# A change to a kernel

A Trainium2 kernel in Tile. Each change is traced through the code before it is run; then its result is given, and at the end why.

## The inputs

From the reference program:

~~~python
D_MODEL = 1024
BATCH = 1
SEQ = 1024
DEPTH = 1
MIX_WIDTH = D_MODEL
RET_HEADS = 4
RET_DK = MIX_WIDTH // (2 * RET_HEADS)
RET_DV = MIX_WIDTH // (2 * RET_HEADS)
RET_WIDTH = RET_HEADS * RET_DV
RET_CHUNK = 128
DIFF_HEADS = 4
DIFF_DQK = MIX_WIDTH // (4 * DIFF_HEADS)
DIFF_DV = 2 * DIFF_DQK
DIFF_WIDTH = DIFF_HEADS * DIFF_DV
Q_BLOCK = 128
IN_SPLITS = [RET_HEADS * RET_DK, RET_HEADS * RET_DK, RET_WIDTH, RET_WIDTH,
             DIFF_HEADS * 2 * DIFF_DQK, DIFF_HEADS * 2 * DIFF_DQK, DIFF_WIDTH]
IN_COLS = sum(IN_SPLITS)
IN_OFFSETS = [int(o) for o in np.cumsum(IN_SPLITS)[:-1]]
PEER_HEADS = 8
PEER_TOPK = 16
N_KEYS = 128
N_EXPERTS = N_KEYS * N_KEYS
PEER_DQ = 256
PEER_TOKEN_BLOCK = 128
RMS_EPS = 1e-6
NEG_INF = -1e30
kernel_name = "hybrid_retnet_diffattn_peer"
_drawn_inputs = setup_inputs
def setup_inputs(seed: int = 0) -> dict:
    key = jax.random.key(seed)
    ks = jax.random.split(key, 13)
    f = jnp.float32
    x = jax.random.normal(ks[0], (BATCH, SEQ, D_MODEL), f)
    norm_mix_g = 1.0 + 0.02 * jax.random.normal(ks[1], (DEPTH, D_MODEL), f)
    w_in = jax.random.normal(ks[2], (DEPTH, D_MODEL, IN_COLS), f) * D_MODEL ** -0.5
    diff_lambda = 0.1 * jax.random.normal(ks[3], (DEPTH, 4, DIFF_DQK), f)
    diff_subln_g = 1.0 + 0.02 * jax.random.normal(ks[4], (DEPTH, DIFF_DV), f)
    w_out = jax.random.normal(ks[5], (DEPTH, MIX_WIDTH, D_MODEL), f) * MIX_WIDTH ** -0.5
    norm_ffn_g = 1.0 + 0.02 * jax.random.normal(ks[6], (DEPTH, D_MODEL), f)
    peer_wq = jax.random.normal(ks[7], (DEPTH, D_MODEL, PEER_HEADS * PEER_DQ), f) * D_MODEL ** -0.5
    peer_subkeys = jax.random.normal(ks[8], (DEPTH, PEER_HEADS, 2, N_KEYS, PEER_DQ // 2), f) * (PEER_DQ // 2) ** -0.5
    peer_u = jax.random.normal(ks[9], (DEPTH, N_EXPERTS, D_MODEL), f) * D_MODEL ** -0.5
    peer_v = jax.random.normal(ks[10], (DEPTH, N_EXPERTS, D_MODEL), f) * PEER_TOPK ** -0.5
    final_norm_g = 1.0 + 0.02 * jax.random.normal(ks[11], (D_MODEL,), f)
    return {"x": x, "norm_mix_g": norm_mix_g, "w_in": w_in, "diff_lambda": diff_lambda,
            "diff_subln_g": diff_subln_g, "w_out": w_out, "norm_ffn_g": norm_ffn_g,
            "peer_wq": peer_wq, "peer_subkeys": peer_subkeys, "peer_u": peer_u,
            "peer_v": peer_v, "final_norm_g": final_norm_g}
def setup_inputs(seed=0):
    import zlib
    import numpy as np
    out = dict(_drawn_inputs(seed))
    spreads = {}
    factors = {'diff_lambda': 7.069, 'diff_subln_g': 4.006, 'norm_ffn_g': 9.808, 'final_norm_g': 8.041}
    for name, (base, spread) in spreads.items():
        noise = np.random.default_rng([zlib.crc32(name.encode()), seed]).standard_normal(out[name].shape)
        drawn = base * np.exp(spread * noise) if base else spread * noise
        out[name] = __import__('jax').numpy.asarray(drawn.astype(out[name].dtype))
    for name, factor in factors.items():
        out[name] = (out[name] * factor).astype(out[name].dtype)
    return out
~~~

## The kernel

This version passes the check below. Parts that the changes do not touch are left out, as marked.

~~~python
import math
from contextlib import ExitStack
from itertools import chain, islice
from types import SimpleNamespace
import numpy as np
import concourse.bass as bass
import concourse.tile as tile
from concourse import mybir
from concourse._compat import with_exitstack
from concourse.masks import make_identity
F32 = mybir.dt.float32
F32R = mybir.dt.float32r
F16 = mybir.dt.float16
BF = mybir.dt.bfloat16
I32 = mybir.dt.int32
U32 = mybir.dt.uint32
AF = mybir.ActivationFunctionType
ALU = mybir.AluOpType
AX = mybir.AxisListType
P = 128
T = 1024
D = 1024
NT = T // P
DC = D // P
H = 4
PH = 8
K = 16
HK = PH * K
NK = 128
EPS = 1e-6
NEG = -1e30
LOW = -3.4e38
GS = 2.0 ** 15
GROUPS = [(0, 3, False), (3, 5, True)]
DT = [t for g0, nt, d in GROUPS if d for t in range(g0, g0 + nt)]
ST = [t for g0, nt, d in GROUPS if not d for t in range(g0, g0 + nt)]
ND, NS = len(DT), len(ST)
TB = ND * P
GC = 32
NGC = TB // GC
GPAD = 128
EG = 4
KEEP = 4
RAW = 4
UG = 4
SPILL = 44
PACE = (2, 1)
SLOW = 4
PER = 2
NC2 = 80
TC = {"schedule_with_timeline_sim": True}
def shape_constants():
    lg = np.log1p(-np.exp2(-5.0 - np.arange(H)))
    j = np.arange(P)
    it = np.where(j[None, None, :] >= j[None, :, None],
                  np.exp(-lg[:, None, None] * (j[None, :, None] + 1.0)), 0.0)
    c = {
        "intra": it.transpose(1, 0, 2).reshape(P, H * P),
        "cross": np.exp(lg[None, :] * (j[:, None] + 1.0)),
        "kdec": np.exp(lg[None, :] * (P - 1.0 - j[:, None])),
        "mask": np.where(j[None, :] > j[:, None], NEG, 0.0),
        "iok": np.broadcast_to(np.arange(K)[None, :], (P, K)),
        "iop": np.broadcast_to(np.repeat(np.arange(NK), 2)[None, :], (P, 2 * NK)),
    }
    off, parts, at = {}, [], 0
    for n, a in c.items():
        off[n] = (at, at + a.shape[1])
        at += a.shape[1]
        parts.append(a)
    big = np.concatenate(parts, axis=1).astype(np.float32)
    slopes = np.exp2(-8.0 * (np.arange(H) + 1.0) / H)
    al = np.zeros((3, H * P + T), np.float32)
    rel = np.arange(T) - (T - P)
    for h in range(H):
        al[0, h * P:(h + 1) * P] = -slopes[h] * j
        al[1:, h * P:(h + 1) * P] = slopes[h]
    al[0, H * P:] = 1.0
    al[1, H * P:] = 128.0 * np.floor(rel / 128.0)
    al[2, H * P:] = rel - 128.0 * np.floor(rel / 128.0)
    return big, off, al, [float(np.exp(g * P)) for g in lg]
BIG, OFF, ALB, CDEC = shape_constants()
@with_exitstack
def layer_kernel(ctx, tc, x, wt, wn, wo, wq, sk, ut, u, v, gmix, gffn, gfin, gsub, dlam, consts, alb, out):
    nc = tc.nc
    V, A, PE, G, SY = nc.vector, nc.scalar, nc.tensor, nc.gpsimd, nc.sync
# ... lines 86 to 89 left out
    dv_d = tc.dram_tile([NT, P, H * P], F32, name="dv_d")
    g_d = tc.dram_tile([NGC, P, NK * GC + GPAD], F32, name="g_d")
    cp = ctx.enter_context(tc.tile_pool(name="cp", bufs=1))
    ident = cp.tile([P, P], F32, name="ident")
    make_identity(nc, ident)
    identb = cp.tile([P, P], BF, name="identb")
    V.tensor_copy(identb, ident)
    iop = cp.tile([P, NK, 2], F16, name="iop")
    iok = cp.tile([P, K], F16, name="iok")
    one = cp.tile([P, 1, 1], U32, name="one")
    V.memset(one, 1)
    eps = cp.tile([P, 1], F32, name="eps")
    V.memset(eps, EPS)
    idxA = [cp.tile([P, HK], I32, name=f"idx{t}") for t in range(NS)]
    gA = [cp.tile([P, HK], F32, name=f"gA{t}") for t in range(NS)]
    S = cp.tile([P, H, P], F32, name="S")
    def rstd(pool, ms, n, name):
        r = pool.tile(list(ms.shape), F32, tag="rs_" + name, name="rs_" + name, bufs=2)
        A.activation(r, ms, AF.Sqrt, bias=eps, scale=1.0 / n)
        V.reciprocal(r, r)
        return r
    def front(m, pp, cst, g0, nt, dense, late):
        n = nt * P
        first, last = g0 == 0, g0 + nt == NT
        halves = [(0, n)] if n <= 512 else [(0, n // 2), (n // 2, n)]
        def bankA(name):
            return pp.tile([P, 2, 512], F32, tag="A", bufs=2, name=name)
        def bankB(name):
            return pp.tile([P, 512], F32, tag="B", bufs=2, name=name)
        def bankT(name):
            return pp.tile([P, 512], F32, tag="T", bufs=2, name=name)
        def big(shape, name, dt=F32):
            return m.tp.tile(shape, dt, tag="big", bufs=m.nbig, name=name)
        def chunk(src, shape):
            raw = wp.tile(shape, F32, tag="raw", bufs=RAW, name="wraw")
            SY.dma_start(raw, src)
            hi = wp.tile(shape, F32R, tag="uh", bufs=2, name="whi")
            A.activation(hi, raw, AF.Copy)
            lo = wp.tile(shape, F32R, tag="ul", bufs=2, name="wlo")
            V.tensor_sub(lo, raw, hi.bitcast(F32))
            return hi, lo
        def mm(ps, a, b, start, stop):
            PE.matmul(ps, a[0], b[0], start=start, stop=False)
            PE.matmul(ps, a[0], b[1], start=False, stop=False)
            PE.matmul(ps, a[1], b[0], start=False, stop=stop)
        def at(ops, *ix):
            return [o[ix] for o in ops]
        def proj_t(src, xs):
            w = chunk(src, [P, DC, P])
            res = []
            for a, b in halves:
                ps = bankT("psT")[:, :b - a]
                for dc in range(DC):
                    mm(ps, at(w, slice(None), dc), at(xs, slice(None), dc, slice(a, b)), dc == 0, dc == DC - 1)
                res.append((a, b, ps))
            return res
        def proj_n(srcs, xs, done):
            ps = []
            while len(ps) < nt:
                if nt - len(ps) == 1 and dense:
                    ps.append(bankT("psN1"))
                else:
                    two = bankA("psN2")
                    ps += [two[:, 0], two[:, 1]]
            for c, src in enumerate(srcs):
                w = chunk(src, [P, 2, 512])
                for t in range(nt):
                    for k in range(2):
                        dc = 2 * c + k
                        mm(ps[t], at(xs, slice(None), dc, slice(t * P, (t + 1) * P)), at(w, slice(None), k),
                           dc == 0, dc == DC - 1)
                if c < len(srcs) - 1:
                    yield
            for t in range(nt):
                done(t, ps[t])
            yield
        def split_t(src_of, name):
            th = m.hp.tile([P, DC, n], F32R, tag="hTh", name=name + "h")
            tl = m.hp.tile([P, DC, n], F32R, tag="hTl", name=name + "l")
            for t in range(nt):
                src = src_of(t)
                srcs = src if isinstance(src, tuple) else (src[:, :512], src[:, 512:])
                for q in range(2):
                    ps = bankB("psX").rearrange("p (c t) -> p c t", c=4)
                    for c in range(4):
                        PE.transpose(ps[:, c], srcs[q][:, c * P:(c + 1) * P], ident)
                    dst = th[:, 4 * q:4 * q + 4, t * P:(t + 1) * P]
                    A.activation(dst, ps, AF.Copy)
                    V.tensor_sub(tl[:, 4 * q:4 * q + 4, t * P:(t + 1) * P], ps, dst.bitcast(F32))
                yield
            return th, tl
        gm = big([P, D], "gmix")
        SY.dma_start(gm, gmix.to_broadcast([P, D]))
        def normed(t):
            ms = m.tp.tile([P, 1], F32, tag="ms", bufs=2, name="ms")
            xt = big([P, D], "xt")
            SY.dma_start(xt, x[g0 + t])
            jk = big([P, D], "jk", BF)
            A.activation(jk, xt, AF.Square, accum_out=ms)
            r = rstd(m.tp, ms, D, "x")
            V.scalar_tensor_tensor(xt, xt, r, gm, op0=ALU.mult, op1=ALU.mult)
            return xt
        hx = yield from split_t(normed, "h")
        rv = m.vp.tile([P, nt, 512], F32, tag="rv", name="rv")
        def put_dv(t, ps):
            dvt = big([P, 512], "dvt")
            A.activation(dvt, ps, AF.Copy)
            SY.dma_start(dv_d[g0 + t], dvt)
        yield from proj_n([wn[c] for c in range(4)], hx, lambda t, ps: A.activation(rv[:, t], ps, AF.Copy))
        yield from proj_n([wn[8 + c] for c in range(4)], hx, put_dv)
        yield "projected"
        fp = m.fp
        yd = fp.tile([P, nt, 512], F32, tag="yd", name="yd")
        msr = fp.tile([P, nt, H], F32, name="msr")
        msd = fp.tile([P, nt, H], F32, name="msd")
        def retention(h):
            qT = wp.tile([P, n], F32, tag="ga", bufs=2, name="qT")
            for a, b, ps in proj_t(wt[2 * h], hx):
                A.activation(qT[:, a:b], ps, AF.Copy)
            yield
            kT = fp.tile([P, n], F32, tag="kT", bufs=2, name="kT")
            for a, b, ps in proj_t(wt[2 * h + 1], hx):
                A.activation(kT[:, a:b], ps, AF.Copy, scale=P ** -0.5)
            yield
            for t in range(nt):
                tg = g0 + t
                sl = slice(t * P, (t + 1) * P)
                vt = rv[:, t, h * P:(h + 1) * P]
                pa = bankT("pa")
                PE.matmul(pa[:, :P], kT[:, sl], qT[:, sl], start=True, stop=True)
                am = fp.tile([P, P], F32, tag="at", bufs=2, name="am")
                V.tensor_mul(am, pa[:, :P], cst["intra"][:, h])
                if tg < NT - 1:
                    PE.transpose(pa[:, P:2 * P], kT[:, sl], ident)
                    kn = fp.tile([P, P], F32, tag="kn", bufs=2, name="kn")
                    A.activation(kn, pa[:, P:2 * P], AF.Copy, scale=cst["kdec"][:, h:h + 1])
                po = bankT("po")
                PE.matmul(po[:, :P], am, vt, start=True, stop=(tg == 0))
                if tg:
                    PE.matmul(po[:, :P], qT[:, sl], S[:, h], start=False, stop=True)
                if tg < NT - 1:
                    PE.matmul(po[:, P:2 * P], kn, vt, start=True, stop=True)
                    if tg:
                        V.scalar_tensor_tensor(S[:, h], S[:, h], CDEC[h], po[:, P:2 * P], op0=ALU.mult, op1=ALU.add)
                    else:
                        V.tensor_copy(S[:, h], po[:, P:2 * P])
                jk = fp.tile([P, P], BF, tag="jk", bufs=2, name="jk")
                A.activation(jk, po[:, :P], AF.Square, scale=cst["cross"][:, h:h + 1],
                             accum_out=msr[:, t, h:h + 1])
                A.activation(vt, po[:, :P], AF.Copy, scale=cst["cross"][:, h:h + 1])
                yield
        def attention(h):
            L = (g0 + nt) * P
            lo0 = g0 * P
            q2 = [fp.tile([P, n], F32R, tag=f"q2{m}", bufs=1, name=f"q2{m}") for m in range(2)]
            for a, b, ps in proj_t(wt[8 + 2 * h], hx):
                for m in range(2):
                    own, oth = slice(64 * m, 64 * m + 64), slice(64 - 64 * m, 128 - 64 * m)
                    A.activation(q2[m][own, a:b], ps[own], AF.Copy, scale=0.125)
                    V.scalar_tensor_tensor(q2[m][oth, a:b], ps[own], 0.125, q2[m][own, a:b].bitcast(F32),
                                           op0=ALU.mult, op1=ALU.subtract)
            yield
            kd2 = fp.tile([P, 2, L], F32R, tag="R", name="kd")
            kd = [kd2[:, m] for m in range(2)]
            kl = fp.tile([P, L], F32R, tag="kl", name="kl")
            if not first:
                for m, tl in enumerate(kd + [kl]):
                    G.dma_start(tl[:, :lo0], kd_d[h, m][:, :lo0])
            dvh = fp.tile([P, g0 + nt, P], F32, tag="dvh", bufs=1, name="dvh")
            SY.dma_start(dvh, dv_d[:g0 + nt, :, h * P:(h + 1) * P].rearrange("t p c -> p t c"))
            for a, b, ps in proj_t(wt[8 + 2 * h + 1], hx):
                sl = slice(lo0 + a, lo0 + b)
                for m in range(2):
# ... lines 263 to 266 left out
            if not last:
                for m, tl in enumerate(kd + [kl]):
                    SY.dma_start(kd_d[h, m][:, lo0:L], tl[:, lo0:].bitcast(F32))
            yield
            for t in range(nt):
                tg = g0 + t
                Lq = (tg + 1) * P
                e, Z = [], fp.tile([P, 4], F32, tag="Z", bufs=2, name="Z")
                for m in range(2):
                    pr = slice(m * 64, (m + 1) * 64)
                    ps = bankA("psS")
                    ql = slice(t * P, (t + 1) * P)
                    for b in range((Lq + 511) // 512):
# ... lines 280 to 286 left out
                        if diag:
                            PE.matmul(o[:, c1 - c0 - P:], identb, cst["mask"], start=False, stop=True)
                    flat = ps.rearrange("p a b -> p (a b)")[:, :Lq]
                    V.tensor_reduce(Z[:, 2 + m:3 + m], flat, axis=AX.X, op=ALU.max, negate=True)
                    em = big([P, Lq], f"e{m}")
                    A.activation(em, flat, AF.Exp, bias=Z[:, 2 + m:3 + m], accum_out=Z[:, m:m + 1])
                    e.append(em)
                rz = fp.tile([P, 3], F32, tag="rz", bufs=2, name="rz")
                V.reciprocal(rz[:, :2], Z[:, :2])
                V.tensor_scalar(rz[:, 2:3], rz[:, 1:2], Z[:, 0:1], cst["nlam"], op0=ALU.mult, op1=ALU.mult)
                V.scalar_tensor_tensor(e[0], e[1], rz[:, 2:3], e[0], op0=ALU.mult, op1=ALU.add)
# ... lines 298 to 305 left out
                for b in range(tg + 1):
                    PE.matmul(po[:, :P], aT[:, b], dvh[:, b], start=(b == 0), stop=(b == tg))
                jk = fp.tile([P, P], BF, tag="jk", bufs=2, name="jk")
                A.activation(jk, po[:, :P], AF.Square, scale=rz[:, 0:1], accum_out=msd[:, t, h:h + 1])
                A.activation(yd[:, t, h * P:(h + 1) * P], po[:, :P], AF.Copy, scale=rz[:, 0:1])
                yield
        yield from retention(0)
        for h in range(H):
            yield from weave(attention(h), retention(h + 1) if h < H - 1 else iter(()))
        rg = fp.tile([P, nt, 512], F32, tag="R", name="rg")
# ... lines 316 to 327 left out
        x2 = [p.tile([P, nt, 512], F32, tag=tg, name="x2" + tg) for p, tg in ((m.vp, "rv"), (fp, "R"))]
# ... lines 329 to 335 left out
        def normed2(t):
            ms = fp.tile([P, 2], F32, tag="ms2", bufs=2, name="ms2")
# ... lines 338 to 340 left out
            mt = fp.tile([P, 1], F32, tag="ms", bufs=2, name="mt")
# ... lines 342 to 350 left out
        nx = yield from split_t(normed2, "n")
        late.nx = nx
        yield "routing"
        tv = fp.tile([P, nt, PH, 2, K], F32, tag="yd", name="tv")
        ti = fp.tile([P, nt, PH, 2, K], U32, tag="R", name="ti")
        for hp in range(2 * PH):
            h = hp // 2
            qT = wp.tile([P, n], F32, tag="ga", bufs=2, name="pqT")
            for a, b, ps in proj_t(wq[hp], nx):
                A.activation(qT[:, a:b], ps, AF.Copy)
            skt = fp.tile([P, NK], F32, tag="skt", bufs=1, name="skt")
            SY.dma_start(skt, sk[hp])
            sc = fp.tile([P, nt, NK], F32, tag="kT", bufs=2, name="sc")
# ... lines 364 to 378 left out
            if hp % 2:
                V.tensor_copy(late.tf[:, :nt, h], ti[:, :, h])
                cd = fp.tile([P, nt, NC2], F32, tag="kl", name="cd")
# ... lines 382 to 393 left out
    class Routed:
        def __init__(self, rp, nt, sfx):
            self.tf = rp.tile([P, nt, PH, 2, K], F16, name="tf" + sfx)
            self.cv = rp.tile([P, nt, PH, K], F32, name="cv" + sfx)
            self.ci = rp.tile([P, nt, PH, K], U32, name="ci" + sfx)
    def decode(rp, late, t, eqs=("eq", 1), tmp="tmp"):
        tmps = rp.tile([P, 8, PH, K], U32, tag=tmp, bufs=1, name="tmps")
        row, col, sh, up = (tmps[:, i] for i in range(4))
        shf, ce = tmps[:, 4].bitcast(F32), tmps[:, 5].bitcast(F32)
        V.tensor_single_scalar(row, late.ci[:, t], 4, op=ALU.logical_shift_right)
        V.tensor_single_scalar(col, late.ci[:, t], K - 1, op=ALU.bitwise_and)
        V.tensor_scalar(shf, row, 1.0, -1.0, op0=ALU.max, op1=ALU.mult)
        V.tensor_scalar_add(sh, shf, 5.0)
        V.tensor_tensor(up, col, sh, op=ALU.logical_shift_right)
        V.tensor_tensor(row, one.to_broadcast([P, PH, K]), row, op=ALU.logical_shift_left)
        V.tensor_single_scalar(row, row, 1, op=ALU.logical_shift_right)
        c2 = rp.tile([P, 2, PH * K, 2], F16, tag="c2", bufs=1, name="c2")
        def two(a):
            return a.rearrange("p h k -> p (h k)")[:, :, None].to_broadcast([P, PH * K, 2])
        V.tensor_tensor(c2[:, 0], two(row), two(up), op=ALU.add)
        V.tensor_tensor(up, up, sh, op=ALU.logical_shift_left)
        V.tensor_tensor(c2[:, 1], two(col), two(up), op=ALU.subtract)
        ij = []
        for p in range(2):
            eq = rp.tile([P, PH, K, K], F16, tag=eqs[0], bufs=eqs[1], name="eq")
            V.tensor_tensor(eq.rearrange("p h k (a b) -> p (h k) a b", b=2),
                            iok.rearrange("p (a b) -> p a b", b=2)[:, None].to_broadcast([P, PH * K, K // 2, 2]),
                            c2[:, p, :, None].to_broadcast([P, PH * K, K // 2, 2]), op=ALU.is_equal)
            V.tensor_tensor(eq, eq, late.tf[:, t, :, p, None, :].to_broadcast([P, PH, K, K]), op=ALU.mult)
            w = K // 2
            while w > 1:
                V.tensor_add(eq[:, :, :, :w], eq[:, :, :, :w], eq[:, :, :, w:2 * w])
                w //= 2
            iF = tmps[:, 6 + p].bitcast(F32)
            V.tensor_add(iF, eq[:, :, :, 0], eq[:, :, :, 1])
            ij.append(iF)
        V.tensor_sub(ce, late.cv[:, t], late.cv[:, t, :, 0:1].to_broadcast([P, PH, K]))
        A.activation(ce, ce, AF.Exp)
        zs = rp.tile([P, PH], F32, tag="zs", bufs=1, name="zs")
        V.tensor_reduce(zs, ce, axis=AX.X, op=ALU.add)
        V.reciprocal(zs, zs)
        return ij[0], ij[1], ce, zs[:, :, None].to_broadcast([P, PH, K])
    def sparse_routes(rp, late, g0, nt, *rooms):
        for lt in range(nt):
            t = ST.index(g0 + lt)
            i1, i2, ce, zi = decode(rp, late, lt, *rooms)
            V.tensor_mul(gA[t].rearrange("p (h k) -> p h k", h=PH), ce, zi)
            V.scalar_tensor_tensor(i1, i1, float(NK), i2, op0=ALU.mult, op1=ALU.add)
            V.tensor_copy(idxA[t].rearrange("p (h k) -> p h k", h=PH), i1)
            yield
    def dense_routes(rp, gp, pp, late):
        for t in range(ND):
            i1, i2, ce, zi = decode(rp, late, t)
            V.tensor_mul(ce, ce, zi)
            ps = pp.tile([P, 4, P], F32, tag="B", bufs=2, name="psR")
            for c, src in enumerate((i1, i2, ce)):
                PE.transpose(ps[:, c], src.rearrange("p h k -> p (h k)"), ident)
            r = rp.tile([P, 4, P], F16, tag="rt", bufs=2, name="rt")
            A.activation(r[:, 0:2], ps[:, 0:2], AF.Copy)
            A.activation(r[:, 2], ps[:, 2], AF.Copy, scale=GS)
            V.scalar_tensor_tensor(r[:, 3], ps[:, 2], GS, r[:, 2], op0=ALU.mult, op1=ALU.subtract)
            yield
            yield from build_g(gp, pp, r, t)
    def build_g(gp, pp, r, tb):
        for s in range(P // GC):
            st = gp.tile([P, NK, GC], F32, tag="st", bufs=2, name="st")
            for q in range(GC // 8):
                t0 = s * GC + q * 8
                oh = gp.tile([P, 4, 4, NK, 2], F16, tag="oh", bufs=2, name="oh")
                def tk(c):
                    return r[:, c, t0:t0 + 8].rearrange("p (a b) -> p a b", b=2)[:, :, None].to_broadcast([P, 4, NK, 2])
# ... lines 465 to 469 left out
                for b in range(2):
                    ps = pp.tile([P, 4, P], F32, tag="BT"[b], bufs=2, name="psG")
# ... lines 472 to 480 left out
    def front_consts(fp, wp):
        cst = {}
        def big(shape, name):
            return wp.tile(shape, F32, tag="raw", bufs=RAW, name=name)
        def bcast(nme, src, w):
            t = fp.tile([P, w], F32, name=nme)
            SY.dma_start(t, src.to_broadcast([P, w]))
            cst[nme] = t
        bcast("gsub", gsub, P)
        A.mul(cst["gsub"], cst["gsub"], 0.8)
        def part(nm, keep=False):
            a, b = OFF[nm]
            s = fp.tile([P, b - a], F32, name="c_" + nm) if keep else big([P, b - a], "c_" + nm)
            SY.dma_start(s, big_c[:, a:b])
            return s
# ... lines 496 to 499 left out
        mb = fp.tile([P, P], BF, name="maskb")
        V.tensor_copy(mb, part("mask"))
        cst["mask"] = mb
        ab = fp.tile([3, H * P + T], BF, name="ab")
# ... lines 504 to 511 left out
        lp = big([P, 4, 64], "lp")
# ... lines 513 to 515 left out
        ls = fp.tile([P, 3], F32, name="ls")
# ... lines 517 to 519 left out
        nl = fp.tile([P, 1], F32, name="nlam")
# ... lines 521 to 523 left out
    def pool(name, es=ctx, **kw):
        return es.enter_context(tc.tile_pool(name=name, bufs=1, reuse_waits="tile", **kw))
    def weave(a, b, na=1, nb=1):
        i = j = 0
        while a is not None or b is not None:
            if b is None or (a is not None and i * nb <= j * na):
                i += 1
                try:
                    yield next(a)
                except StopIteration:
                    a = None
            else:
                j += 1
                try:
                    yield next(b)
                except StopIteration:
                    b = None
    def last_dve():
        ins = nc.cur_bb.bb.instructions
        return next(i for i in reversed(ins) if i.engine == V.engine).name
    gates = []
    def gated(g):
        for y in g:
            gates.extend([last_dve()] * PER)
            yield y
    def run(g):
        for _ in g:
            pass
    def until(g, mark):
        for y in g:
            if y == mark:
                return
            yield y
    sp = pool("sp")
    lp = pool("lp")
    wp = pool("wp")
    cst = front_consts(cp, wp)
    HB = TB // 2
    (s0, sn, _), (d0, dn, _) = GROUPS
    late = Routed(lp, dn, "d")
    units = [(t, hf) for t in range(ND) for hf in range(2)]
    def load_u(ei):
        raw = wp.tile([P, DC, P], F32, tag="raw", bufs=RAW, name="uraw")
        SY.dma_start(raw, ut[ei])
        uh = wp.tile([P, DC, P], F32R, tag="uh", bufs=2, name="uh")
        A.activation(uh, raw, AF.Copy)
        ul = wp.tile([P, DC, P], F32R, tag="ul", bufs=2, name="ul")
        V.tensor_sub(ul, raw, uh.bitcast(F32))
        return uh, ul
    def experts_in(ei, bank):
        uh, ul = load_u(ei)
        xh, xl = late.nx
        ga = wp.tile([P, TB], F32, tag="ga", bufs=2, name="ga")
        for hf in range(2):
            sl = slice(hf * HB, (hf + 1) * HB)
            ps = bank(hf)[:, :HB]
            for dc in range(DC):
                PE.matmul(ps, uh[:, dc], xh[:, dc, sl], start=(dc == 0), stop=False)
                PE.matmul(ps, uh[:, dc], xl[:, dc, sl], start=False, stop=False)
                PE.matmul(ps, ul[:, dc], xh[:, dc, sl], start=False, stop=(dc == DC - 1))
            A.activation(ga[:, sl], ps, AF.Gelu)
        return ga
    def spills(pf):
        for ei in range(SPILL):
            two = pf.tile([P, 2, 512], F32, tag="A", bufs=2, name="psHs")
            SY.dma_start(hs_d[ei], experts_in(ei, lambda hf: two[:, hf]))
            yield
    with ExitStack() as es:
        pf = pool("pf", es, space=bass.MemoryType.PSUM)
        ms, md = SimpleNamespace(), SimpleNamespace()
        with ExitStack() as e2:
            fs = pool("fs", e2)
            ms.tp = ms.hp = ms.vp = ms.fp = fs
            ms.nbig = md.nbig = 4
            md.tp, md.hp, md.vp = fs, wp, lp
            lates = Routed(fs, sn, "s")
            gs = front(ms, pf, cst, s0, sn, False, lates)
            gd = front(md, pf, cst, d0, dn, True, late)
            run(until(gs, "routing"))
            run(weave(chain(gs, sparse_routes(fs, lates, s0, sn, ("big", 4), "rv")), until(gd, "projected"), 19, 13))
        with ExitStack() as e2:
            fd = pool("fd", e2)
            md.tp = md.fp = fd
            md.nbig = 4
            run(gated(until(gd, "routing")))
            gh = spills(pf)
            run(weave(gd, islice(gh, 16 // SLOW), SLOW, 1))
        gp = pool("gp", es)
        run(weave(dense_routes(gp, gp, pf, late), gh, *PACE))
        gates.append(last_dve())
    pd = pool("pd", space=bass.MemoryType.PSUM)
    kept = {un: pd.tile([P, 512], F32, name=f"kp{i}") for i, un in enumerate(units[:KEEP])}
    dp = pool("dp")
    gfb = lp.tile([P, D], F32, tag="rv", name="gfb")
    SY.dma_start(gfb, gfin.to_broadcast([P, D]))
    def finish(pl, acc, t, j):
        m = pl.tile([P, 1], F32, tag="fms", bufs=2, name="fms")
        A.activation(j, acc, AF.Square, accum_out=m)
        r = rstd(pl, m, D, "f")
        V.scalar_tensor_tensor(j, acc, r, gfb, op0=ALU.mult, op1=ALU.mult)
        SY.dma_start(out[t], j)
    acc = {}
    for un in units[KEEP:]:
        acc[un] = dp.tile([P, 512], F32, name=f"acc{un[0]}{un[1]}")
        SY.dma_start(acc[un], x2_d[DT[un[0]]][:, 512 * un[1]:512 * (un[1] + 1)])
    NG = NK // EG
    for g in range(NG):
        gt = dp.tile([P, NGC, EG, GC], F32, tag="gt", bufs=1, name="gt")
        SY.dma_start(gt.rearrange("p c e t -> p c (e t)"),
                     g_d[:, :, g * EG * GC:(g + 1) * EG * GC].rearrange("c p x -> p c x"))
        Wh, Wl, Vh, Vl = [], [], [], []
        def vmm(ps, un, e, start, stop):
            sl = slice(un[0] * P, (un[0] + 1) * P)
            so = slice(un[1] * 512, (un[1] + 1) * 512)
            PE.matmul(ps, Wh[e][:, sl], Vh[e][:, so], start=start, stop=False)
            PE.matmul(ps, Wh[e][:, sl], Vl[e][:, so], start=False, stop=False)
            PE.matmul(ps, Wl[e][:, sl], Vh[e][:, so], start=False, stop=stop)
        for e in range(EG):
            ei = g * EG + e
            if ei < SPILL:
                ga = wp.tile([P, TB], F32, tag="ga", bufs=2, name="gl")
                SY.dma_start(ga, hs_d[ei])
            else:
                ga = experts_in(ei, lambda hf: pd.tile([P, 512], F32, tag="H", bufs=2, name="psH"))
            gv = ga.rearrange("p (c t) -> p c t", t=GC)
            V.tensor_mul(gv, gv, gt[:, :, e])
            wh = dp.tile([P, TB], F32R, tag="wh", bufs=EG, name="wh")
            A.activation(wh, ga, AF.Copy)
            wl = dp.tile([P, TB], F32R, tag="wl", bufs=EG, name="wl")
            V.tensor_sub(wl, ga, wh.bitcast(F32))
            vr = wp.tile([P, D], F32, tag="raw", bufs=RAW, name="vraw")
            SY.dma_start(vr, v[ei * P:(ei + 1) * P])
            vh = dp.tile([P, D], F32R, tag="vh", bufs=EG, name="vh")
            A.activation(vh, vr, AF.Copy)
            vl = dp.tile([P, D], F32R, tag="vl", bufs=EG, name="vl")
            V.tensor_sub(vl, vr, vh.bitcast(F32))
            Wh.append(wh), Wl.append(wl), Vh.append(vh), Vl.append(vl)
        for es in (range(EG - 1), (EG - 1,)):
            for un in kept:
                for e in es:
                    vmm(kept[un], un, e, g == 0 and e == 0, g == NG - 1 and e == EG - 1)
        for un in units[KEEP:]:
            ps = pd.tile([P, 512], F32, tag="V", bufs=2, name="psV")
            for e in range(EG):
                vmm(ps, un, e, e == 0, e == EG - 1)
            V.tensor_add(acc[un], ps, acc[un])
    for t in range(ND):
        a = wp.tile([P, D], F32, tag="raw", bufs=RAW, name="fa")
# ... lines 672 to 678 left out
        finish(dp, a, DT[t], wp.tile([P, D], F32, tag="raw", bufs=RAW, name="fin"))
    nth = 0
    def gate(ins):
        nonlocal nth
        tc.add_manual_dep(ins.ins, gates[min(nth, len(gates) - 1)],
                          mybir.DependencyInfo(mybir.DependencyClass.NoSync, mybir.DependencyReason.DATA),
                          reason="pace of the gathered experts")
        nth += 1
    for t in range(NS):
        xt = sp.tile([P, D], F32, tag="sx", name="sx")
        SY.dma_start(xt, xn_d[t])
        ac = sp.tile([P, D], F32, tag="sa", name="sa")
        SY.dma_start(ac, x2_d[ST[t]])
        hs = sp.tile([P, HK], F32, tag="shs", name="shs")
        for k in range(HK):
            ug = sp.tile([P, D], F32, tag="ug", bufs=UG, name="ug")
# ... lines 695 to 699 left out
        for k in range(HK):
            vg = sp.tile([P, D], F32, tag="ug", bufs=UG, name="vg")
# ... lines 702 to 704 left out
        finish(sp, ac, ST[t], sp.tile([P, D], F32, tag="ug", bufs=UG, name="sfin"))
# ... lines 706 to 717 left out
    wq = peer_wq[0].reshape(DC, P, 16, P).transpose(2, 1, 0, 3).reshape(16, P, D)
# ... lines 719 to 726 left out
def kernel(**inputs):
    import concourse.bacc as bacc
    from concourse.bass_utils import run_bass_kernel_spmd
    arrays = {n: np.ascontiguousarray(a) for n, a in layouts(**{n: np.asarray(a) for n, a in inputs.items()}).items()}
    nc = bacc.Bacc("TRN2", target_bir_lowering=False, num_devices=1)
    args = {n: nc.dram_tensor("in_" + n, a.shape, mybir.dt.from_np(a.dtype), kind="ExternalInput").ap()
            for n, a in arrays.items()}
    res = nc.dram_tensor("out_0", (NT, P, D), F32, kind="ExternalOutput").ap()
    with tile.TileContext(nc, **TC) as tc:
        layer_kernel(tc, **args, out=res)
    r = run_bass_kernel_spmd(nc, [{"in_" + n: a for n, a in arrays.items()}], core_ids=[0])
    return r.results[0]["out_0"].reshape(1, T, D)
~~~

## The check

Each version is built for the chip and then run in the instruction-level simulator with its race detector on. The run must end, and the outputs must be finite and agree with the reference within bounds. A version can fail by a data race, a semaphore race, a deadlock, NaN or inf, wrong values, a read of memory that it has not written, or a refusal by the build. The simulator fills memory that was never written with NaN and refuses most reads of bytes that still belong to an earlier tile. Tile gives a tile its slot at its first write; tiles of one tag take their slots in the order in which the code first writes them, while other ready work may be reordered; a deadlock over slots is found when the kernel is built.

## Change 1, to the kernel above

~~~diff
--- before.py
+++ after.py
@@ -43,10 +43,10 @@
 KEEP = 4
 RAW = 4
 UG = 4
-SPILL = 44
+SPILL = 46
 PACE = (2, 1)
 SLOW = 4
-PER = 2
+PER = (1.75, 0.0)
 NC2 = 80
 TC = {"schedule_with_timeline_sim": True}
 def shape_constants():
@@ -117,7 +117,7 @@
         def bankB(name):
             return pp.tile([P, 512], F32, tag="B", bufs=2, name=name)
         def bankT(name):
-            return pp.tile([P, 512], F32, tag="T", bufs=2, name=name)
+            return pp.tile([P, 512], F32, tag="T", name=name)
         def big(shape, name, dt=F32):
             return m.tp.tile(shape, dt, tag="big", bufs=m.nbig, name=name)
         def chunk(src, shape):
@@ -134,11 +134,11 @@
             PE.matmul(ps, a[1], b[0], start=False, stop=stop)
         def at(ops, *ix):
             return [o[ix] for o in ops]
-        def proj_t(src, xs):
+        def proj_t(src, xs, tags="TT"):
             w = chunk(src, [P, DC, P])
             res = []
-            for a, b in halves:
-                ps = bankT("psT")[:, :b - a]
+            for (a, b), tag in zip(halves, tags):
+                ps = pp.tile([P, 512], F32, tag=tag, name="psT")[:, :b - a]
                 for dc in range(DC):
                     mm(ps, at(w, slice(None), dc), at(xs, slice(None), dc, slice(a, b)), dc == 0, dc == DC - 1)
                 res.append((a, b, ps))
@@ -198,50 +198,54 @@
         yield from proj_n([wn[c] for c in range(4)], hx, lambda t, ps: A.activation(rv[:, t], ps, AF.Copy))
         yield from proj_n([wn[8 + c] for c in range(4)], hx, put_dv)
         yield "projected"
-        fp = m.fp
+        fp, ap = m.fp, m.ap
         yd = fp.tile([P, nt, 512], F32, tag="yd", name="yd")
+        big([P, D], "low")
         msr = fp.tile([P, nt, H], F32, name="msr")
         msd = fp.tile([P, nt, H], F32, name="msd")
-        def retention(h):
+        L = (g0 + nt) * P
+        lo0 = g0 * P
+        ops = {}
+        def ret_proj(h):
             qT = wp.tile([P, n], F32, tag="ga", bufs=2, name="qT")
             for a, b, ps in proj_t(wt[2 * h], hx):
                 A.activation(qT[:, a:b], ps, AF.Copy)
             yield
-            kT = fp.tile([P, n], F32, tag="kT", bufs=2, name="kT")
+            kT = ap.tile([P, n], F32, tag="kT", bufs=2, name="kT")
             for a, b, ps in proj_t(wt[2 * h + 1], hx):
                 A.activation(kT[:, a:b], ps, AF.Copy, scale=P ** -0.5)
-            yield
+            ops[h] = [qT, kT]
+            yield
+        def retention(h):
+            qT, kT = ops[h][:2]
             for t in range(nt):
                 tg = g0 + t
                 sl = slice(t * P, (t + 1) * P)
                 vt = rv[:, t, h * P:(h + 1) * P]
-                pa = bankT("pa")
-                PE.matmul(pa[:, :P], kT[:, sl], qT[:, sl], start=True, stop=True)
-                am = fp.tile([P, P], F32, tag="at", bufs=2, name="am")
-                V.tensor_mul(am, pa[:, :P], cst["intra"][:, h])
+                bank = pp.tile([P, 4, P], F32, tag="R", name="ret")
+                PE.matmul(bank[:, 0], kT[:, sl], qT[:, sl], start=True, stop=True)
+                am = ap.tile([P, P], F32, tag="at", bufs=2, name="am")
+                V.tensor_mul(am, bank[:, 0], cst["intra"][:, h])
                 if tg < NT - 1:
-                    PE.transpose(pa[:, P:2 * P], kT[:, sl], ident)
-                    kn = fp.tile([P, P], F32, tag="kn", bufs=2, name="kn")
-                    A.activation(kn, pa[:, P:2 * P], AF.Copy, scale=cst["kdec"][:, h:h + 1])
-                po = bankT("po")
-                PE.matmul(po[:, :P], am, vt, start=True, stop=(tg == 0))
+                    PE.transpose(bank[:, 1], kT[:, sl], ident)
+                    kn = ap.tile([P, P], F32, tag="kn", bufs=2, name="kn")
+                    A.activation(kn, bank[:, 1], AF.Copy, scale=cst["kdec"][:, h:h + 1])
+                PE.matmul(bank[:, 2], am, vt, start=True, stop=(tg == 0))
                 if tg:
-                    PE.matmul(po[:, :P], qT[:, sl], S[:, h], start=False, stop=True)
+                    PE.matmul(bank[:, 2], qT[:, sl], S[:, h], start=False, stop=True)
                 if tg < NT - 1:
-                    PE.matmul(po[:, P:2 * P], kn, vt, start=True, stop=True)
+                    PE.matmul(bank[:, 3], kn, vt, start=True, stop=True)
                     if tg:
-                        V.scalar_tensor_tensor(S[:, h], S[:, h], CDEC[h], po[:, P:2 * P], op0=ALU.mult, op1=ALU.add)
+                        V.scalar_tensor_tensor(S[:, h], S[:, h], CDEC[h], bank[:, 3], op0=ALU.mult, op1=ALU.add)
                     else:
-                        V.tensor_copy(S[:, h], po[:, P:2 * P])
-                jk = fp.tile([P, P], BF, tag="jk", bufs=2, name="jk")
-                A.activation(jk, po[:, :P], AF.Square, scale=cst["cross"][:, h:h + 1],
+                        V.tensor_copy(S[:, h], bank[:, 3])
+                jk = ap.tile([P, P], BF, tag="jk", bufs=2, name="jk")
+                A.activation(jk, bank[:, 2], AF.Square, scale=cst["cross"][:, h:h + 1],
                              accum_out=msr[:, t, h:h + 1])
-                A.activation(vt, po[:, :P], AF.Copy, scale=cst["cross"][:, h:h + 1])
+                A.activation(vt, bank[:, 2], AF.Copy, scale=cst["cross"][:, h:h + 1])
                 yield
-        def attention(h):
-            L = (g0 + nt) * P
-            lo0 = g0 * P
-            q2 = [fp.tile([P, n], F32R, tag=f"q2{m}", bufs=1, name=f"q2{m}") for m in range(2)]
+        def att_proj(h):
+            q2 = [ap.tile([P, n], F32R, tag=f"q2{m}", bufs=2, name=f"q2{m}") for m in range(2)]
             for a, b, ps in proj_t(wt[8 + 2 * h], hx):
                 for m in range(2):
                     own, oth = slice(64 * m, 64 * m + 64), slice(64 - 64 * m, 128 - 64 * m)
@@ -249,14 +253,12 @@
                     V.scalar_tensor_tensor(q2[m][oth, a:b], ps[own], 0.125, q2[m][own, a:b].bitcast(F32),
                                            op0=ALU.mult, op1=ALU.subtract)
             yield
-            kd2 = fp.tile([P, 2, L], F32R, tag="R", name="kd")
+            kd2 = ap.tile([P, 2, L], F32R, tag="kd", name="kd") if h % 2 else fp.tile([P, 2, L], F32R, tag="R", name="kd")
             kd = [kd2[:, m] for m in range(2)]
-            kl = fp.tile([P, L], F32R, tag="kl", name="kl")
+            kl = ap.tile([P, L], F32R, tag="kl", bufs=2, name="kl")
             if not first:
                 for m, tl in enumerate(kd + [kl]):
                     G.dma_start(tl[:, :lo0], kd_d[h, m][:, :lo0])
-            dvh = fp.tile([P, g0 + nt, P], F32, tag="dvh", bufs=1, name="dvh")
-            SY.dma_start(dvh, dv_d[:g0 + nt, :, h * P:(h + 1) * P].rearrange("t p c -> p t c"))
             for a, b, ps in proj_t(wt[8 + 2 * h + 1], hx):
                 sl = slice(lo0 + a, lo0 + b)
                 for m in range(2):
@@ -267,14 +269,20 @@
             if not last:
                 for m, tl in enumerate(kd + [kl]):
                     SY.dma_start(kd_d[h, m][:, lo0:L], tl[:, lo0:].bitcast(F32))
-            yield
+            ops[h] += [q2, kd, kl]
+            yield
+        def attention(h):
+            q2, kd, kl = ops[h][2:]
+            dvh = ap.tile([P, g0 + nt, P], F32, tag="dvh", bufs=1, name="dvh")
+            SY.dma_start(dvh, dv_d[:g0 + nt, :, h * P:(h + 1) * P].rearrange("t p c -> p t c"))
             for t in range(nt):
                 tg = g0 + t
                 Lq = (tg + 1) * P
-                e, Z = [], fp.tile([P, 4], F32, tag="Z", bufs=2, name="Z")
+                e, Z = [], ap.tile([P, 4], F32, tag="Z", bufs=2, name="Z")
+                both = bankA("psS") if Lq <= 512 else None
                 for m in range(2):
                     pr = slice(m * 64, (m + 1) * 64)
-                    ps = bankA("psS")
+                    ps = bankA("psS") if both is None else both[:, m:m + 1]
                     ql = slice(t * P, (t + 1) * P)
                     for b in range((Lq + 511) // 512):
                         c0, c1 = b * 512, min(Lq, b * 512 + 512)
@@ -287,11 +295,16 @@
                         if diag:
                             PE.matmul(o[:, c1 - c0 - P:], identb, cst["mask"], start=False, stop=True)
                     flat = ps.rearrange("p a b -> p (a b)")[:, :Lq]
-                    V.tensor_reduce(Z[:, 2 + m:3 + m], flat, axis=AX.X, op=ALU.max, negate=True)
+                    if both is None:
+                        V.tensor_reduce(Z[:, 2 + m:3 + m], flat, axis=AX.X, op=ALU.max, negate=True)
+                    elif m == 1:
+                        V.tensor_reduce(Z[:, 2:4], both[:, :, :Lq], axis=AX.X, op=ALU.max, negate=True)
+                    e.append(flat)
+                for m in range(2):
                     em = big([P, Lq], f"e{m}")
-                    A.activation(em, flat, AF.Exp, bias=Z[:, 2 + m:3 + m], accum_out=Z[:, m:m + 1])
-                    e.append(em)
-                rz = fp.tile([P, 3], F32, tag="rz", bufs=2, name="rz")
+                    A.activation(em, e[m], AF.Exp, bias=Z[:, 2 + m:3 + m], accum_out=Z[:, m:m + 1])
+                    e[m] = em
+                rz = ap.tile([P, 3], F32, tag="rz", bufs=2, name="rz")
                 V.reciprocal(rz[:, :2], Z[:, :2])
                 V.tensor_scalar(rz[:, 2:3], rz[:, 1:2], Z[:, 0:1], cst["nlam"], op0=ALU.mult, op1=ALU.mult)
                 V.scalar_tensor_tensor(e[0], e[1], rz[:, 2:3], e[0], op0=ALU.mult, op1=ALU.add)
@@ -305,13 +318,17 @@
                 po = bankB("pov")
                 for b in range(tg + 1):
                     PE.matmul(po[:, :P], aT[:, b], dvh[:, b], start=(b == 0), stop=(b == tg))
-                jk = fp.tile([P, P], BF, tag="jk", bufs=2, name="jk")
+                jk = ap.tile([P, P], BF, tag="jk", bufs=2, name="jk")
                 A.activation(jk, po[:, :P], AF.Square, scale=rz[:, 0:1], accum_out=msd[:, t, h:h + 1])
                 A.activation(yd[:, t, h * P:(h + 1) * P], po[:, :P], AF.Copy, scale=rz[:, 0:1])
                 yield
-        yield from retention(0)
+        yield from ret_proj(0)
+        yield from att_proj(0)
         for h in range(H):
-            yield from weave(attention(h), retention(h + 1) if h < H - 1 else iter(()))
+            tiles = weave(retention(h), attention(h))
+            nxt = chain(ret_proj(h + 1), att_proj(h + 1)) if h < H - 1 else iter(())
+            yield from weave(tiles, nxt, 2 * nt, 4)
+        yield "mixed"
         rg = fp.tile([P, nt, 512], F32, tag="R", name="rg")
         yield from proj_n([wn[4 + c] for c in range(4)], hx,
                           lambda t, ps: A.activation(rg[:, t], ps, AF.Silu))
@@ -348,6 +365,7 @@
             if not dense:
                 SY.dma_start(xn_d[ST.index(g0 + t)], xt)
             return xt
+        m.hp = m.np
         nx = yield from split_t(normed2, "n")
         late.nx = nx
         yield "routing"
@@ -356,7 +374,7 @@
         for hp in range(2 * PH):
             h = hp // 2
             qT = wp.tile([P, n], F32, tag="ga", bufs=2, name="pqT")
-            for a, b, ps in proj_t(wq[hp], nx):
+            for a, b, ps in proj_t(wq[hp], nx, "TR" if hp % 2 or dense else "RT"):
                 A.activation(qT[:, a:b], ps, AF.Copy)
             skt = fp.tile([P, NK], F32, tag="skt", bufs=1, name="skt")
             SY.dma_start(skt, sk[hp])
@@ -378,7 +396,7 @@
                 V.max_index(b[:, 8:], a[:, 8:], s)
             if hp % 2:
                 V.tensor_copy(late.tf[:, :nt, h], ti[:, :, h])
-                cd = fp.tile([P, nt, NC2], F32, tag="kl", name="cd")
+                cd = fp.tile([P, nt, NC2], F32, tag="kl", bufs=2, name="cd")
                 for o, i0, ni, nj in ((0, 0, 2, 16), (32, 2, 2, 8), (48, 4, 4, 4), (64, 8, 8, 2)):
                     V.tensor_tensor(cd[:, :, o:o + ni * nj].rearrange("p t (i j) -> p t i j", j=nj),
                                     tv[:, :, h, 0, i0:i0 + ni, None].to_broadcast([P, nt, ni, nj]),
@@ -392,12 +410,12 @@
                     V.max_index(b[:, 8:], a[:, 8:], c)
             yield
     class Routed:
-        def __init__(self, rp, nt, sfx):
-            self.tf = rp.tile([P, nt, PH, 2, K], F16, name="tf" + sfx)
-            self.cv = rp.tile([P, nt, PH, K], F32, name="cv" + sfx)
-            self.ci = rp.tile([P, nt, PH, K], U32, name="ci" + sfx)
-    def decode(rp, late, t, eqs=("eq", 1), tmp="tmp"):
-        tmps = rp.tile([P, 8, PH, K], U32, tag=tmp, bufs=1, name="tmps")
+        def __init__(self, rp, nt, sfx, tags=("tf", "cv", "ci")):
+            self.tf = rp.tile([P, nt, PH, 2, K], F16, tag=tags[0], name="tf" + sfx)
+            self.cv = rp.tile([P, nt, PH, K], F32, tag=tags[1], name="cv" + sfx)
+            self.ci = rp.tile([P, nt, PH, K], U32, tag=tags[2], name="ci" + sfx)
+    def decode(rp, late, t, eqs=("eq", 1), tmp=("tmp", 1), cs=("c2", 1)):
+        tmps = rp.tile([P, 8, PH, K], U32, tag=tmp[0], bufs=tmp[1], name="tmps")
         row, col, sh, up = (tmps[:, i] for i in range(4))
         shf, ce = tmps[:, 4].bitcast(F32), tmps[:, 5].bitcast(F32)
         V.tensor_single_scalar(row, late.ci[:, t], 4, op=ALU.logical_shift_right)
@@ -407,7 +425,7 @@
         V.tensor_tensor(up, col, sh, op=ALU.logical_shift_right)
         V.tensor_tensor(row, one.to_broadcast([P, PH, K]), row, op=ALU.logical_shift_left)
         V.tensor_single_scalar(row, row, 1, op=ALU.logical_shift_right)
-        c2 = rp.tile([P, 2, PH * K, 2], F16, tag="c2", bufs=1, name="c2")
+        c2 = rp.tile([P, 2, PH * K, 2], F16, tag=cs[0], bufs=cs[1], name="c2")
         def two(a):
             return a.rearrange("p h k -> p (h k)")[:, :, None].to_broadcast([P, PH * K, 2])
         V.tensor_tensor(c2[:, 0], two(row), two(up), op=ALU.add)
@@ -468,7 +486,7 @@
                 V.tensor_tensor(oh[:, 2], oh[:, 1], tk(2), op=ALU.mult)
                 V.tensor_tensor(oh[:, 3], oh[:, 1], tk(3), op=ALU.mult)
                 for b in range(2):
-                    ps = pp.tile([P, 4, P], F32, tag="BT"[b], bufs=2, name="psG")
+                    ps = pp.tile([P, 4, P], F32, tag="B", bufs=2, name="psG")
                     for k in range(4):
                         tt = 4 * b + k
                         for c in (2, 3):
@@ -542,9 +560,13 @@
         ins = nc.cur_bb.bb.instructions
         return next(i for i in reversed(ins) if i.engine == V.engine).name
     gates = []
-    def gated(g):
+    def gated(g, per):
+        due = 0.0
         for y in g:
-            gates.extend([last_dve()] * PER)
+            due += per
+            while due >= 1.0:
+                gates.append(last_dve())
+                due -= 1.0
             yield y
     def run(g):
         for _ in g:
@@ -593,28 +615,34 @@
         ms, md = SimpleNamespace(), SimpleNamespace()
         with ExitStack() as e2:
             fs = pool("fs", e2)
-            ms.tp = ms.hp = ms.vp = ms.fp = fs
+            ms.tp = ms.vp = ms.fp = fs
+            ms.hp = md.hp = md.np = wp
             ms.nbig = md.nbig = 4
-            md.tp, md.hp, md.vp = fs, wp, lp
-            lates = Routed(fs, sn, "s")
+            md.tp, md.vp = fs, lp
+            lates = Routed(sp, sn, "s", ("sx", "sa", "shs"))
             gs = front(ms, pf, cst, s0, sn, False, lates)
             gd = front(md, pf, cst, d0, dn, True, late)
+            with ExitStack() as e3:
+                ms.ap = pool("fa", e3)
+                run(until(gs, "mixed"))
+            ms.np = pool("fn", e2)
             run(until(gs, "routing"))
-            run(weave(chain(gs, sparse_routes(fs, lates, s0, sn, ("big", 4), "rv")), until(gd, "projected"), 19, 13))
+            run(weave(gs, until(gd, "projected"), 16, 13))
         with ExitStack() as e2:
             fd = pool("fd", e2)
-            md.tp = md.fp = fd
-            md.nbig = 4
-            run(gated(until(gd, "routing")))
+            md.tp = md.ap = md.fp = fd
+            ug = ("ug", UG)
+            run(gated(weave(until(gd, "routing"), sparse_routes(sp, lates, s0, sn, ug, ug, ug), 6, 1), PER[0]))
             gh = spills(pf)
             run(weave(gd, islice(gh, 16 // SLOW), SLOW, 1))
         gp = pool("gp", es)
-        run(weave(dense_routes(gp, gp, pf, late), gh, *PACE))
+        run(gated(weave(dense_routes(gp, gp, pf, late), gh, *PACE), PER[1]))
         gates.append(last_dve())
     pd = pool("pd", space=bass.MemoryType.PSUM)
     kept = {un: pd.tile([P, 512], F32, name=f"kp{i}") for i, un in enumerate(units[:KEEP])}
     dp = pool("dp")
-    gfb = lp.tile([P, D], F32, tag="rv", name="gfb")
+    wide = lp.tile([P, 5, 512], F32, tag="rv", name="wide")
+    gfb = wide[:, :2].rearrange("p a b -> p (a b)")
     SY.dma_start(gfb, gfin.to_broadcast([P, D]))
     def finish(pl, acc, t, j):
         m = pl.tile([P, 1], F32, tag="fms", bufs=2, name="fms")
@@ -623,8 +651,8 @@
         V.scalar_tensor_tensor(j, acc, r, gfb, op0=ALU.mult, op1=ALU.mult)
         SY.dma_start(out[t], j)
     acc = {}
-    for un in units[KEEP:]:
-        acc[un] = dp.tile([P, 512], F32, name=f"acc{un[0]}{un[1]}")
+    for i, un in enumerate(units[KEEP:]):
+        acc[un] = wide[:, 2 + i] if i < 3 else lp.tile([P, 512], F32, tag="tf cv ci".split()[i - 3], name=f"acc{i}")
         SY.dma_start(acc[un], x2_d[DT[un[0]]][:, 512 * un[1]:512 * (un[1] + 1)])
     NG = NK // EG
     for g in range(NG):
@@ -647,26 +675,28 @@
                 ga = experts_in(ei, lambda hf: pd.tile([P, 512], F32, tag="H", bufs=2, name="psH"))
             gv = ga.rearrange("p (c t) -> p c t", t=GC)
             V.tensor_mul(gv, gv, gt[:, :, e])
-            wh = dp.tile([P, TB], F32R, tag="wh", bufs=EG, name="wh")
+            wh = dp.tile([P, TB], F32R, tag="wh", bufs=EG + 1, name="wh")
             A.activation(wh, ga, AF.Copy)
-            wl = dp.tile([P, TB], F32R, tag="wl", bufs=EG, name="wl")
+            wl = dp.tile([P, TB], F32R, tag="wl", bufs=EG + 1, name="wl")
             V.tensor_sub(wl, ga, wh.bitcast(F32))
             vr = wp.tile([P, D], F32, tag="raw", bufs=RAW, name="vraw")
             SY.dma_start(vr, v[ei * P:(ei + 1) * P])
-            vh = dp.tile([P, D], F32R, tag="vh", bufs=EG, name="vh")
+            vh = dp.tile([P, D], F32R, tag="vh", bufs=EG + 1, name="vh")
             A.activation(vh, vr, AF.Copy)
-            vl = dp.tile([P, D], F32R, tag="vl", bufs=EG, name="vl")
+            vl = dp.tile([P, D], F32R, tag="vl", bufs=EG + 1, name="vl")
             V.tensor_sub(vl, vr, vh.bitcast(F32))
             Wh.append(wh), Wl.append(wl), Vh.append(vh), Vl.append(vl)
-        for es in (range(EG - 1), (EG - 1,)):
-            for un in kept:
-                for e in es:
-                    vmm(kept[un], un, e, g == 0 and e == 0, g == NG - 1 and e == EG - 1)
-        for un in units[KEEP:]:
-            ps = pd.tile([P, 512], F32, tag="V", bufs=2, name="psV")
-            for e in range(EG):
-                vmm(ps, un, e, e == 0, e == EG - 1)
-            V.tensor_add(acc[un], ps, acc[un])
+        for part in (units[:KEEP // 2], units[KEEP:], units[KEEP // 2:KEEP]):
+            if part[0] in kept:
+                for e in range(EG):
+                    for un in part:
+                        vmm(kept[un], un, e, g == 0 and e == 0, g == NG - 1 and e == EG - 1)
+                continue
+            for un in part:
+                ps = pd.tile([P, 512], F32, tag="V", bufs=2, name="psV")
+                for e in range(EG):
+                    vmm(ps, un, e, e == 0, e == EG - 1)
+                V.tensor_add(acc[un], ps, acc[un])
     for t in range(ND):
         a = wp.tile([P, D], F32, tag="raw", bufs=RAW, name="fa")
         for hf in range(2):
~~~

### Trace

**Step 1. The hunks, in order.**
- Constants: `SPILL` 44→46; `PER` becomes the tuple `(1.75, 0.0)`.
- `bankT`: loses `bufs=2`, so tag T falls to the pool default of 1.
- `proj_t`: takes a tag per half, default `"TT"`.
- Front: new pool handle `m.ap`; an extra `big([P, D], "low")`; projections split into `ret_proj` and `att_proj`, handing operands on through `ops`.
- `retention`: `pa`/`po` become one bank of tag R with four [P,128] quarters.
- `att_proj`: `q2` and `kl` get two buffers; `kd` uses R (SBUF) for even heads and `kd` for odd.
- `attention`: both score maps share one A tile when `Lq <= 512`; exponentials move after the maxima.
- A `"mixed"` mark; `m.hp = m.np` before the last split.
- Routing: `proj_t(wq[hp], nx, "TR" if hp%2 or dense else "RT")`; `cd` gets two buffers.
- `Routed` and `decode` take tags; `lates` and the sparse decode live in `sp`.
- `psG` uses only B; `gated` takes a rate.
- Driver: pools `fa` and `fn`; the weave is 16:13 instead of 19:13; sparse routes are woven into the dense mixing.
- Tail: `acc` moves into `lp`; `wh`, `wl`, `vh`, `vl` get `EG + 1`; the order over kept units changes.

**Step 2. PSUM space.** Pool `pf`: A is 2 tiles × 2 banks = 4, B is 2, T is 1, R is 1. That is 8 banks, all that the Trainium skill's PSUM page gives. It fits, with no spare bank.

**Step 3. Retention in one bank.** Could a `start` in a quarter wipe another quarter's open sum? Quarter 2 runs start (`am, vt`), then accumulates `qT, S`; quarter 3's start comes after that in code. The score and transpose starts come before. The PSUM page says a first matmul clears the bits of the whole bank, not its data, and matmuls run in issue order. `PE.matmul(bank[:, 2], qT[:, sl], S[:, h], start=False, stop=True)` precedes quarter 3's start, so the sum is whole by then.

**Step 4. `proj_t` with one T slot.** Dense n=640 gives halves (0,320) and (320,640), both on T. The second half's first matmul waits for the first tile's release, whose readers are `A.activation(qT[:, a:b], ps, ...)`, coded later. That reader needs only the first half's matmuls and the destination slot. Other ready work may pass the waiting matmul, so this pair alone does not lock.

**Step 5. Shared scores.** `both` is [P,2,512]; map m writes `both[:, m:m+1]`, and at m=1 the reduction writes `Z[:, 2:4]` before either exponential reads its bias. The bias is therefore written first. The left-out matmul lines use `ps`, unseen.

**Step 6. Single T slot under the 16:13 weave.** Who holds T across yields? Dense `proj_n` with nt=5 takes `bankA`, `bankA`, then `bankT("psN1")`, because `nt - len(ps) == 1 and dense`. That tile is written in chunk c=0 and read only by `done` after c=3, so T is held over three yields. In `run(weave(gs, until(gd, "projected"), 16, 13))`, gs is meanwhile routing, and its odd `hp` also asks for T (n=384 is one half, and the zip takes the first letter). Question: does the weave put such requests inside the window?

**Step 7. The weave by hand.** a advances when `i*13 <= j*16`. gd's steps j=1..5 are `split_t`'s five yields; j=6 is chunk 0, j=7 chunk 1, j=8 chunk 2, j=9 chunk 3 and `done`. gs's step i does hp=i-1.
- First trips: a1, b1, a2, b2, a3, b3, a4, b4, a5, b5.
- At i=5, j=5: 65≤80 gives a6; 78≤80 gives a7 (hp6, R); 91>80 gives b6.
- 91≤96 gives a8 (hp7, odd, T); 104>96 gives b7.
- 104≤112 gives a9 (hp8, even, R); 117>112 gives b8.
- 117≤128 gives a10 (hp9, odd, T); 130>128 gives b9.

So two T requests, hp7 and hp9, lie between psN1's first write and its last matmul.

**Step 8. Are the weights free to go around them?** Both streams load through `chunk`, with tags `uh` and `ul` in `wp`, `bufs=2`. Name the tiles in code order: u0=c0, u1=hp7, u2=c1, u3=hp8, u4=c2, u5=hp9, u6=c3.
- u0 and u1 take the two slots. hp7's matmuls write T, held by psN1, so u1 stays.
- u0 is freed by c0's matmuls; u2 takes its slot and is freed by c1's matmuls.
- u3 takes it. hp8 writes R, whose earlier holder hp6 does not wait for psN1. u3 is freed.
- u4 takes it and c2's matmuls free it.
- u5 takes it. hp9's T tile must be first written after hp7's, which is blocked, so u5 stays.
- u6 needs a slot: u1 and u5 hold both.

The last chunk's weights therefore cannot be written before hp7 or hp9 runs. Those wait for T; T waits for psN1's release; that waits for `done`, which follows c3's matmuls, which read u6. The cycle is closed.

**Step 9. Is there an escape by reordering?** Could hp7's T tile be written before psN1? Tiles of one tag are first written in code order, and c0's t=4 matmul precedes a8. Could u6 pass u5? The same rule forbids it within `uh`. Could hp7 run on R? `"TR" if hp % 2` with a single half takes "T". Could the load be skipped? `w = chunk(src, [P, 2, 512])` comes before each chunk's matmuls. In the previous kernel T had two slots, so psN1 held one and the routing projections used the other; that second slot went with the `bufs=2` on `bankT`. The cycle stands whatever order the ready work takes.

**Step 10. Remaining places, briefly.**
- The second dense projection, j=10..13, has hp12 (R), hp13 (T) and hp14 (R) between its steps. Only one T waiter there, so one `uh` slot remains in use.
- `ms.hp = md.hp = wp`: gd's `hTh` waits for gs's mx, last read by the `wo` projections before "routing"; gs's last split goes to `fn`. No cycle.
- Sparse decode puts `tmps`, `c2` and two `eq` in `ug`, exactly four slots; each has its last reader before the next decode needs it.
- `acc`: six units; three in `wide[:, 2..4]`, three on tags tf, cv, ci; each is loaded by DMA before `tensor_add`.
- Kept units: each has its own start at g=0, e=0 and its stop at the last pair.
- `low` is never written, so it gains no slot at a first write and nothing reads it.

**Step 11. Weighing.** The lock of steps 6 to 9 is certain on every schedule and arises when the kernel is built, before any value is computed. None of the other places traced gives a fault that comes earlier. The forecast is a deadlock over T and `uh`/`ul` between psN1's fourth chunk and the routing projections hp7 and hp9.

Verdict before the run: it deadlocks (chance of passing: 6 in 100).

### Result

The version deadlocked.

~~~text
DeadlockException: Deadlock detected!
Tile sx_24014 (needed by I-24015, InstDMACopy from kernel.py::719) is waiting for a slot of tag 'sx' (without tag= or offset=, a tile's tag is its name) of pool 'sp' (bufs=1); all of that tag's slots are held by tfs_143.
Tile sa_24016 (needed by I-24017, InstDMACopy from kernel.py::721) is waiting for a slot of tag 'sa' (without tag= or offset=, a tile's tag is its name) of pool 'sp' (bufs=1); all of that tag's slots are held by cvs_144.
Tile psT_2643 (needed by I-2644, InstMatmult from kernel.py::132) is waiting for a slot of tag 'T' of pool 'pf' (bufs=1); all of that tag's slots are held by psN1_2599.
Tile skt_2782 (needed by I-2783, InstDMACopy from kernel.py::380) is waiting for a slot of tag 'skt' (without tag= or offset=, a tile's tag is its name) of pool 'fs' (bufs=1); all of that tag's slots are held by skt_2669.
Tile whi_2920 (needed by I-2921, InstActivation from kernel.py::127) is waiting for a slot of tag 'uh' of pool 'wp' (bufs=2); all of that tag's slots are held by whi_2639, whi_2844.
Tile wraw_3132 (needed by I-3133, InstDMACopy from kernel.py::125) is waiting for a slot of tag 'raw' of pool 'wp' (bufs=4); all of that tag's slots are held by wraw_2918, wraw_2960, wraw_3016, wraw_3095.
If the tiles on a line above must be live at the same time, raise bufs= for their tag or give some of them another tag.
  line 765, in kernel: with tile.TileContext(nc, **TC) as tc:
~~~

## Trying a fix

Steps 6 to 9 found this fault: psT_2643 is hp7's bank, psN1_2599 the dense fifth tile, and whi_2639 and whi_2844 are u1 and u5, which block u6, whi_2920. Routing must avoid psN1's tag; psN1 on R with sparse routing wholly on T supplies that.

~~~diff
--- before.py
+++ after.py
@@ -148,5 +148,5 @@
             while len(ps) < nt:
                 if nt - len(ps) == 1 and dense:
-                    ps.append(bankT("psN1"))
+                    ps.append(pp.tile([P, 512], F32, tag="R", name="psN1"))
                 else:
                     two = bankA("psN2")
@@ -375,5 +375,5 @@
             h = hp // 2
             qT = wp.tile([P, n], F32, tag="ga", bufs=2, name="pqT")
-            for a, b, ps in proj_t(wq[hp], nx, "TR" if hp % 2 or dense else "RT"):
+            for a, b, ps in proj_t(wq[hp], nx, "TR" if dense else "T"):
                 A.activation(qT[:, a:b], ps, AF.Copy)
             skt = fp.tile([P, NK], F32, tag="skt", bufs=1, name="skt")
~~~

psN1 now holds R across its yields, and woven sparse routing asks only for T, so hp7 and hp9 release their weights and the fourth chunk loads. PSUM stays at 8 banks. Dense retention and dense routing use R only outside those projections. The sx and sa waits should end with sparse decoding. What remains is SBUF space and a fault in left-out lines or the later dense stages, which the first deadlock could have hidden. Chance of passing: 80 in 100.

The patched version passed the check.

The run confirms that the two hunks together let the build order the kernel and its outputs agree; the patched version was not run on a chip. Neither hunk was tested alone. The patch cures the fault for the check. It gives up the T and R alternation of sparse routing projections. "asks only for T" is proven for those projections only: the score lines are left out. The try's "must" is stronger than the lock needs: by the reasoning of step 10, one waiting projection in the window would leave a `uh` slot free.

## Why change 1 failed

The rule that decides the case is the one the check states: a tile takes its slot at its first write, and tiles of one tag are first written in code order. A tile held across yields therefore keeps its slot while the woven stream asks for it. That alone is only a wait; it becomes a deadlock because the two projections waiting on T hold both slots of `uh`, and psN1's own last chunk needs one of them. Before the change `bufs=2` on `bankT` left a second slot of T for the routing projections.

On a chip. The build stops while the instructions are being ordered, so no program exists and nothing reaches a chip.

The trace in hindsight. The forecast was right. Steps 6 to 9 decided it, and they hold. That the two holders of `uh` are hp7 and hp9, and the waiter the fourth chunk, is likely, since the message names no `hp` or chunk. Step 10's "Only one T waiter there" concerns the second projection, whose matmuls the failing build did not reach. Step 5 rested on left-out matmul lines. The failing run left the other places of step 10 open; the pass of the patched version does not conflict with them.

To carry over. When a change cuts a tag to one slot, look for a tile of that tag held across yields, and run the weave by hand to see whether the other stream asks for it in that window while pinning shared weight slots.
